# A change to a kernel

A Trainium2 kernel in raw Bass. Each change is traced through the code before it is run; then its result is given, and at the end why.

## The inputs

From the reference program:

~~~python
D_MODEL = 1024
BATCH = 1
SEQ = 256
DEPTH = 1
DEC_BATCH = 1
DEC_SEQ = 1024
PAST_LEN = 512
GRID_W = 64
D_CONV = 512
CONV_WIDTH = 31
N_HEADS_NA = 8
HEAD_DIM = 64
D_ATTN = N_HEADS_NA * HEAD_DIM
NA_ROWS_MAX = 8
NA_COLS = 16
N_EXPERTS = 16
D_EXPERT = 2048
EC_CAPACITY = 2
N_MOD = 6
EPS = 1e-6
D_IN = 2 * D_CONV + 3 * D_ATTN + 2 * D_MODEL
kernel_name = "hybrid_conformer_natten_ec_diffusion_step"
_drawn_inputs = setup_inputs
def setup_inputs(seed: int = 0) -> dict:
    key = jax.random.key(seed)
    ks = jax.random.split(key, 24)
    def nrm(k, shape, scale):
        return jax.random.normal(k, shape, jnp.float32) * scale
    L = DEPTH
    return {
        'x_prompt': nrm(ks[0], (BATCH, SEQ, D_MODEL), 1.0),
        'x_sample': nrm(ks[1], (DEC_BATCH, DEC_SEQ, D_MODEL), 1.0),
        'cache_ctx_k': nrm(ks[2], (DEC_BATCH, L, PAST_LEN, N_HEADS_NA, HEAD_DIM), 1.0),
        'cache_ctx_v': nrm(ks[3], (DEC_BATCH, L, PAST_LEN, N_HEADS_NA, HEAD_DIM), 1.0),
        'c': nrm(ks[4], (DEC_BATCH, D_MODEL), 1.0),
        'c_ctx': nrm(ks[5], (D_MODEL,), 1.0),
        'w_ada': nrm(ks[6], (L, D_MODEL, N_MOD * D_MODEL), 0.5 * D_MODEL ** -0.5),
        'b_ada': nrm(ks[7], (L, N_MOD * D_MODEL), 0.02),
        'norm1_g': 1.0 + nrm(ks[8], (L, D_MODEL), 0.02),
        'w_in': nrm(ks[9], (L, D_MODEL, D_IN), D_MODEL ** -0.5),
        'conv_dw_w': nrm(ks[10], (L, CONV_WIDTH, D_CONV), CONV_WIDTH ** -0.5),
        'conv_dw_b': nrm(ks[11], (L, D_CONV), 0.02),
        'conv_ln_g': 1.0 + nrm(ks[12], (L, D_CONV), 0.02),
        'conv_ln_b': nrm(ks[13], (L, D_CONV), 0.02),
        'w_conv_pw': nrm(ks[14], (L, D_CONV, D_MODEL), D_CONV ** -0.5),
        'na_rpb': nrm(ks[15], (L, N_HEADS_NA, 2 * NA_ROWS_MAX - 1, 2 * NA_COLS - 1), 0.1),
        'w_attn_o': nrm(ks[16], (L, D_ATTN, D_MODEL), D_ATTN ** -0.5),
        'w_out': nrm(ks[17], (L, D_MODEL, D_MODEL), D_MODEL ** -0.5),
        'norm2_g': 1.0 + nrm(ks[18], (L, D_MODEL), 0.02),
        'w_router': nrm(ks[19], (L, D_MODEL, N_EXPERTS), D_MODEL ** -0.5),
        'w_gate_e': nrm(ks[20], (L, N_EXPERTS, D_MODEL, D_EXPERT), D_MODEL ** -0.5),
        'w_up_e': nrm(ks[21], (L, N_EXPERTS, D_MODEL, D_EXPERT), D_MODEL ** -0.5),
        'w_down_e': nrm(ks[22], (L, N_EXPERTS, D_EXPERT, D_MODEL), D_EXPERT ** -0.5),
        'final_g': 1.0 + nrm(ks[23], (D_MODEL,), 0.02),
    }
def setup_inputs(seed=0):
    import zlib
    import numpy as np
    out = dict(_drawn_inputs(seed))
    spreads = {}
    factors = {'cache_ctx_k': 6.553,
     'cache_ctx_v': 5.582,
     'norm1_g': 3.104,
     'conv_dw_b': 8.0,
     'conv_ln_g': 8.0,
     'conv_ln_b': 8.0,
     'na_rpb': 174.183,
     'norm2_g': 7.209,
     'final_g': 23.729}
    for name, (base, spread) in spreads.items():
        noise = np.random.default_rng([zlib.crc32(name.encode()), seed]).standard_normal(out[name].shape)
        drawn = base * np.exp(spread * noise) if base else spread * noise
        out[name] = __import__('jax').numpy.asarray(drawn.astype(out[name].dtype))
    for name, factor in factors.items():
        out[name] = (out[name] * factor).astype(out[name].dtype)
    return out
~~~

## The kernel

This version passes the check below. Parts that the changes do not touch are left out, as marked.

~~~python
from contextlib import ExitStack
import numpy as np
import concourse.bass as bass
from concourse import mybir
ALU = mybir.AluOpType
ACT = mybir.ActivationFunctionType
F32 = mybir.dt.float32
F32R = mybir.dt.float32r
U32 = mybir.dt.uint32
AX_X = mybir.AxisListType.X
ds = bass.ds
P = 128
D = 1024
KD = D // P
TS, TP = 1024, 256
T = TS + TP
NT = T // P
GRID_W = 64
# ... lines 19 to 21 left out
KC = DC // P
TAPS = 31
PAD = TAPS // 2
DH = 64
HEADS = 8
NE = 16
DE = 2048
KE = DE // P
CAP_S, CAP_P = 2 * TS // NE, 2 * TP // NE
CAP = CAP_S + CAP_P
EPS = 1e-6
MASKED = -1e30
RPB_R, RPB_C = 15, 31
# ... lines 35 to 39 left out
CONV_AT = [0, 512, TS + 2 * PAD]
# ... lines 41 to 54 left out
def backbone(nc, A, O):
    ctx = ExitStack()
    with ctx:
        def sem(name):
            return ctx.enter_context(nc.semaphore(name))
        arena_at = -(-nc.sbuf_base // 32) * 32
        arena = ctx.enter_context(nc.sbuf_tensor("arena", [P, 53120], F32))
        def at(off, *dims):
            n = int(np.prod(dims))
            v = arena[:, off:off + n]
            if len(dims) == 1:
                return v
            names = "abcd"[:len(dims)]
            return v.rearrange(f"p ({' '.join(names)}) -> p {' '.join(names)}",
                               **{k: d for k, d in zip(names, dims)})
# ... lines 70 to 75 stand in the diff
        R = 36760
# ... lines 77 to 79 left out
        qT = at(Q, KC, T)
# ... lines 81 to 91 left out
        S = at(R + 4096, 2, 576)
# ... lines 93 to 106 left out
        m_up = [rounded_at(f"m_up{i}", 16384 + 1024 * i, KD, P) for i in range(2)]
        m_down = [rounded_at(f"m_down{i}", 18432 + 1024 * i, KD, P) for i in range(2)]
        x1 = at(R, NT, D)
# ... lines 110 to 126 stand in the diff
            v = at(C, *dims)
            C += int(np.prod(dims))
            return v
        ident, ones = const(P), const(P)
        colv = const(92)
        cs = const(KD, 32)
        csum = const(2)
        modraw, mod = const(48, 2), const(48, 2)
        A1, A2 = const(KD, 2), const(KD, 2)
# ... lines 136 to 138 left out
        eps = const(1)
        small = const(3, 16)
        marks = const(16)
        eps_zero = const(64)
        otok = const(2, P)
        mx, nmx, sums = const(2, 3), const(2), const(4, 2)
        rsum, rinv = const(4), const(4)
        lg, aff = const(NT, NE), const(NT, NE)
        gT, iT = const(2, NE), const(2, NE + 1)
        gidx, sidx = const(2), const(2)
# ... lines 149 to 155 stand in the diff
        mask = at(C + 2 * SLOTS * GRID_W, 10, GRID_W)
        gs = [at(GLU + 4096, 2, 512), at(C, 2, 512)]
        diag = at(C + D, 2, P)
# ... lines 159 to 166 left out
        sh1, sc1, g1c, sh2, sc2, g2c = (mod[:, 8 * i:8 * i + 8, :] for i in range(6))
        xhat = nc.dram_tensor("xhat", (T, D), F32, kind="Internal").ap()
        yacc = nc.dram_tensor("yacc", (T, D), F32, kind="Internal").ap()
        RP = 64
# ... lines 171 to 178 left out
        w_g = A["w_gate_e"][0].rearrange("e (k p) n -> e p k n", p=P)
        w_u = A["w_up_e"][0].rearrange("e (k p) n -> e p k n", p=P)
        w_d = A["w_down_e"][0].rearrange("e (k p) n -> e p k n", p=P)
        rows_in, dwr_in, wr_in, mask_in = (sem(n) for n in ("rows_in", "dwr_in", "wr_in", "mask_in"))
        x_in = [sem(f"x_in{tc}") for tc in range(3)]
        kraw_in, vc_in, fg_in = (sem(n) for n in ("kraw_in", "vc_in", "fg_in"))
        wo_in = [sem(f"wo_in{q}") for q in range(KD // 2)]
        ws_in = [sem(f"ws_in{i}") for i in range(4)]
        wm_in = [sem(f"wm_in{i}") for i in range(2)]
# ... lines 188 to 194 stand in the diff
        mod1_ok, mod2_ok = sem("mod1_ok"), sem("mod2_ok")
# ... lines 196 to 211 left out
        g1_diag, g1_ps, g1_ok = sem("g1_diag"), sem("g1_ps"), sem("g1_ok")
        o6_ready, o6_done, x1_ok, sq6, std6, xs6 = (sem(n) for n in ("o6_ready", "o6_done", "x1_ok", "sq6", "std6", "xs6"))
        x_in6 = sem("x_in6")
        t6_ready, t6_act, t6_dve = sem("t6_ready"), sem("t6_act"), sem("t6_dve")
        lg_ready, ex_in, ex_ok, aff_ok, aT_ready, aT_ok, topk_ok, kt_ready, kt_ok = (
            sem(n) for n in ("lg_ready", "ex_in", "ex_ok", "aff_ok", "aT_ready", "aT_ok", "topk_ok", "kt_ready", "kt_ok"))
        xhat_out, state_out, y_out = sem("xhat_out"), sem("state_out"), sem("y_out")
# ... lines 219 to 231 stand in the diff
        for i in range(TP // P):
# ... lines 233 to 280 left out
        def _(sp):
# ... lines 282 to 367 left out
            sp.wait_ge(m_done, 26)
# ... lines 369 to 382 stand in the diff
            def xhat_store(t):
                sp.wait_ge(xs6, t + 1)
                sp.dma_start(xhat[P * t:P * t + P, :], x1[:, t, :]).then_inc(xhat_out, 16)
# ... lines 386 to 390 left out
            for c in range(6):
# ... lines 392 to 418 stand in the diff
                sp.dma_start(dst, yo[:, t, :]).then_inc(y_out, 16)
            sp.wait_ge(y_out, 16 * NT)
            for tc, (_, n) in enumerate(TOK):
                sp.wait_ge(x1_out[tc], 16 * (n // P))
        @block.gpsimd
        def _(pool):
# ... lines 425 to 432 stand in the diff
            nc.gpsimd.memset(glu, 0.0).then_inc(pads, 1)
# ... lines 434 to 438 left out
            for hh in range(2):
                for par in range(2):
# ... lines 441 to 451 left out
                    for u in range(NU):
# ... lines 453 to 458 left out
                        half = slice(64 * hd, 64 * hd + 64)
# ... lines 460 to 464 left out
            def gather(e):
                pool.wait_ge(gidx_ok, e + 1)
                if not isinstance(e, int):
                    pool.wait_ge(tin_ready, e * 16)
                pool.sem_inc(pool_turn, 1)
                for i, cap in enumerate((CAP_S, CAP_P)):
# ... lines 471 to 503 stand in the diff
                    last = mm(bank[b][32 * g:32 * g + 32, 0:256], cs[:, k, :], ws[s][:, k, :], k < 4, k >= 4)
# ... lines 505 to 511 stand in the diff
                last.then_inc(ada_cols, 1)
# ... lines 513 to 717 left out
            for t in range(NT):
                last = tr(bank[3][:, NE * t:NE * t + NE], lgT[:, P * t:P * t + P], NE)
            last.then_inc(lg_ready, 1)
            pe.wait_ge(aff_ok, 1)
# ... lines 722 to 780 stand in the diff
                act.wait_ge(ada_ready, n)
                A_(modrow[:, b - 6, :], bank[b][:, 0:256], ACT.Copy).then_inc(ada_row, 1)
            def ada_copy(b, n, tile0):
                act.wait_ge(ada_cols, n)
                A_(modraw[:, ds(tile0, 2), :], bank[b][:, 256:260].rearrange("p (a c) -> p a c", c=2), ACT.Copy).then_inc(ada_copied, 1)
# ... lines 786 to 815 left out
            for g, (c, tc) in enumerate(tile_groups()):
                if g % 2 == 0:
                    t0, n = TOK[tc]
                    cnd = 1 if tc == 2 else 0
                    A_(hT[:, c, t0:t0 + n], hT[:, c, t0:t0 + n], ACT.Identity, bias=sh1[:, c, cnd:cnd + 1],
                       scale=A1[:, c, cnd:cnd + 1]).then_inc(h_act, 1)
            with act.Fori(0, 2) as i:
                for jj in range(2):
                    for tc, (t0, n) in enumerate(TOK):
# ... lines 825 to 828 left out
                        ada_steps(tc, i * 4 + (2 * jj + 8), i * 8 + (16 + 4 * jj))
            with act.Fori(0, 2) as i:
                for jj in range(2):
# ... lines 832 to 838 stand in the diff
                jj, t = divmod(n, NT)
                act.wait_ge(v_ready, n + 1)
                A_(vtok[:, t, 256 * jj:256 * jj + 256], bank[n % 6][:, 0:256], ACT.Copy).then_inc(v_done, 1)
            def squares(tc):
                t0, n = TOK[tc]
                c0 = CONV_AT[tc]
                act.wait_ge(ln_mid, 4 * (tc + 1))
                A_(sq[tc % 2][:, :, 0:n], conv[:, :, c0:c0 + n], ACT.Square).then_inc(ln_sq, 1)
# ... lines 847 to 883 left out
            with act.Fori(0, 2) as hh:
                for par in range(2):
                    hp = hh * 2 + par
                    su = hh * (2 * NU) + par * NU
                    for kind, n in plan:
                        if kind == "E":
# ... lines 890 to 893 left out
                            if u >= 4:
                                act.wait_ge(sum_ok, su + (u - 3))
                            if u >= 2:
                                act.wait_ge(tg_ready, hh * (2 * NG) + (par * NG + gprev))
# ... lines 898 to 904 stand in the diff
                                A_(Pr[:, u % 2, 0:TP], bank[SC[u % 2]][:, 0:TP], ACT.Exp, bias=nmx[:, u % 2:u % 2 + 1],
                                   accum_out=sums[:, u % 4, 1:2]).then_inc(p_ok, 1)
# ... lines 907 to 987 left out
# ... lines 988 to 1012 stand in the diff
                if t % 2:
                    act.wait_ge(sq8, t + 1)
                    A_(std[:, t - 1:t + 1], ss[:, t - 1:t + 1], ACT.Sqrt, bias=eps, scale=1.0 / D).then_inc(std8, 1)
        @block.vector
        def _(dve):
# ... lines 1018 to 1023 left out
            V_.memset(marks[:, 0:1], 0.0).then_inc(ada_copied, 2)
            V_.memset(marks[:, 1:2], 0.0).then_inc(u_free, 3)
# ... lines 1026 to 1033 stand in the diff
            V_.tensor_copy(dw, bank[5][:, 0:P].rearrange("p (k t) -> p k t", t=32)[:, :, 0:TAPS]).then_inc(dw_ok, 1)
# ... lines 1035 to 1259 left out
            rt = [0]
            def rlink(ins):
                rt[0] += 1
                ins.then_inc(router, 1)
# ... lines 1264 to 1269 stand in the diff
            dve.wait_ge(lg_ready, 1)
            lgp = bank[3][:, 0:NT * NE].rearrange("p (t e) -> p t e", e=NE)
            rlink(V_.tensor_reduce(small[:, 0, 0:NT], lgp, AX_X, ALU.max))
            V_.tensor_tensor(lg, lgp, small[:, 0, 0:NT].unsqueeze(2).to_broadcast((P, NT, NE)), ALU.subtract).then_inc(ex_in, 1)
# ... lines 1274 to 1281 left out
            idx8 = idxu.bitcast(U32)
            src = [affT[0:GP, 0:TS // 2], work[0:GP, :]]
            for r in range(CAP_S // 8):
                v8 = vals[0:GP, 8 * r:8 * r + 8]
                rlink(V_.max(v8, src[r % 2]))
                V_.max_index(idx8[0:GP, 8 * r:8 * r + 8], v8, src[r % 2])
# ... lines 1288 to 1294 stand in the diff
            early, late, early_i, late_i = (bank[5][:, GP * i + c:GP * i + c + NE] for i, c in ((0, 0), (1, 32), (2, 0), (3, 32)))
            first, apart = gT[:, 1, :], lg[:, 0, :]
            V_.tensor_copy(lg[:, 1, :], late).then_inc(router, 1)
            V_.tensor_copy(lg[:, 2, :], late_i).then_inc(router, 1)
            rt[0] += 2
            dve.wait_ge(router, rt[0])
            V_.tensor_tensor(gT[:, 0, :], early, lg[:, 1, :], ALU.max).then_inc(router, 1)
            V_.tensor_tensor(first, early, lg[:, 1, :], ALU.is_ge).then_inc(router, 1)
            rt[0] += 2
# ... lines 1304 to 1339 stand in the diff
                    dve.wait_ge(std8, t // 2 + 1)
                    V_.reciprocal(rstd[:, t:t + 2], std[:, t:t + 2]).then_inc(rinv6, 1)
                    dve.wait_ge(rinv6, t // 2 + 4)
                V_.scalar_tensor_tensor(out=yo[:, t, :], in0=yf[:, t, :], scalar=rstd[:, t:t + 1], in1=fgb,
                                        op0=ALU.mult, op1=ALU.mult).then_inc(y_ok, 1)
_OUTS = {"y_prompt": (1, TP, D), "y_sample": (1, TS, D), "state_k": (1, 1, TP, HEADS, DH), "state_v": (1, 1, TP, HEADS, DH)}
def kernel(**inputs):
# ... lines 1347 to 1351 left out
    for name, a in dict(inputs, window_masks=window_masks()).items():
        a = np.ascontiguousarray(a)
        arrays[f"in_{name}"] = a
        ins[name] = nc.dram_tensor(f"in_{name}", a.shape, mybir.dt.from_np(a.dtype), kind="ExternalInput").ap()
# ... lines 1356 to 1360 left out
~~~

## The check

Each version is built for the chip and then run in the instruction-level simulator with its race detector on. The run must end, and the outputs must be finite and agree with the reference within bounds. A version can fail by a data race, a semaphore race, a deadlock, NaN or inf, wrong values, a read of memory that it has not written, or a refusal by the build. The simulator fills memory that was never written with NaN and refuses most reads of bytes that still belong to an earlier tile.

## Change 1, to the kernel above

~~~diff
--- before.py
+++ after.py
@@ -70,6 +70,9 @@
         def rounded_at(name, off, *dims):
             v = nc.alloc_sbuf_tensor_at(name, [P, int(np.prod(dims))], F32R, offset=arena_at + 4 * off)
             return v[:, :].rearrange("p (a b) -> p a b", a=dims[0])
+        def plain_at(name, off, *dims):
+            v = nc.alloc_sbuf_tensor_at(name, [P, int(np.prod(dims))], F32, offset=arena_at + 4 * off)
+            return v[:, :].rearrange("p (a b) -> p a b", a=dims[0])
         bank = [ctx.enter_context(nc.psum_tensor(f"bank{i}", [P, 512], F32)) for i in range(8)]
         HT, CONV, GLU = 0, 10240, 15480
         Q, K, V = 21400, 26520, 31640
@@ -110,17 +113,35 @@
         g1row = at(20480, 2, D)
         mt6 = at(22528, 2, 512)
         h2T = at(K, KD, T)
-        slot = [at(4096 * i, 16, 256) for i in range(6)]
-        M7 = 26520
-        xeT = at(M7, KD, CAP)
-        hid = at(M7 + 1280, KE, CAP)
-        yT = at(M7 + 3840, KD, CAP)
-        sil = at(M7 + 5120, 2, CAP)
-        xg = at(M7 + 5440, 2, D)
-        ye = at(M7 + 7488, 2, D)
+        NG8, ND4 = DE // 256, 4
+        NCH = NG8 + ND4
+        slot = [plain_at(f"slot{i}", 4096 * i, 16, 256) for i in range(6)]
+        slot_lo = [rounded_at(f"slot_lo{i}", 4096 * i, 16, 256) for i in range(6)]
+        e_hi = [rounded_at(f"e_hi{i}", 38808 + 4096 * i, 16, 256) for i in range(2)]
+        def halves(t):
+            return t.rearrange("p (a k) n -> p a k n", a=2)
+        def wide(t):
+            return t.rearrange("p (f q) n -> p f (q n)", f=4)
+        M7 = 24576
+        g2row = at(M7, D)
+        g2p = at(M7 + 1024, 256)
+        xeT = at(M7 + 1280, KD, CAP_S)
+        xe_lo = rounded_at("xe_lo", M7 + 1280, KD, CAP_S)
+        xe_hi = rounded_at("xe_hi", M7 + 2304, KD, CAP_S)
+        xpT = at(M7 + 3328, KD, CAP_P)
+        hT_hi = rounded_at("hT_hi", M7 + 3584, KE, CAP_S)
+        hT_lo = rounded_at("hT_lo", M7 + 5632, KE, CAP_S)
+        hpT = at(M7 + 7680, KE, CAP_P)
+        hid = at(M7 + 8192, 2, 256)
+        sil = at(M7 + 8704, 2, 256)
+        pv = at(M7 + 9216, 2, P)
+        psil = at(M7 + 9472, 2, 64)
+        xg = at(M7 + 9600, 2, D)
+        ye = at(M7 + 11648, D)
+        yep = at(M7 + 12672, 256)
         yf = at(0, NT, D)
         yo = at(10240, NT, D)
-        fgb = at(R, D)
+        fgb = at(20480, D)
         C = R + 10240
         def const(*dims):
             nonlocal C
@@ -149,7 +170,8 @@
         GP = 2 * 32 + NE
         vals, valsR, idxu = const(P), const(P), const(P)
         idxf, idxfR = const(P), const(P)
-        half_off = const(1)
+        half_off, quarter = const(1), const(1)
+        iP = const(NE)
         rows, dwr = at(C, P), at(C + P, DC)
         modrow = at(C + P + DC, 2, 256)
         braw = at(C, 2, SLOTS, GRID_W)
@@ -188,7 +210,7 @@
         slot_in = [sem(f"slot_in{i}") for i in range(6)]
         bias_in, b14_ok = sem("bias_in"), sem("b14_ok")
         rpb_zero, rpb_done = sem("rpb_zero"), sem("rpb_done")
-        idents, cs_zero, csum_ok = sem("idents"), sem("cs_zero"), sem("csum_ok")
+        idents = sem("idents")
         pre = sem("pre")
         colv_ok, cs_ok, dw_ok = sem("colv_ok"), sem("cs_ok"), sem("dw_ok")
         ada_ready, ada_row, ada_cols, ada_copied = sem("ada_ready"), sem("ada_row"), sem("ada_cols"), sem("ada_copied")
@@ -219,13 +241,15 @@
         x1_out = [sem(f"x1_out{tc}") for tc in range(3)]
         lgT_ready, lgT_ok = sem("lgT_ready"), sem("lgT_ok")
         gidx_ok, gathered, tin_ready, xe_act, xe_dve = (sem(n) for n in ("gidx_ok", "gathered", "tin_ready", "xe_act", "xe_dve"))
-        gu_ready, silu_ok, hid_ok, y_ready, yT_ok = (sem(n) for n in ("gu_ready", "silu_ok", "hid_ok", "y_ready", "yT_ok"))
-        tb_ready, ye_ok, sidx_ok, scattered = sem("tb_ready"), sem("ye_ok"), sem("sidx_ok"), sem("scattered")
+        gu_ready, silu_ok, hid_ok, down_ready = (sem(n) for n in ("gu_ready", "silu_ok", "hid_ok", "down_ready"))
+        ehi_ok, elo_ok, xhi_ok, xlo_ok = sem("ehi_ok"), sem("elo_ok"), sem("xhi_ok"), sem("xlo_ok")
+        ht_ready, hhi_ok, hlo_ok = sem("ht_ready"), sem("hhi_ok"), sem("hlo_ok")
+        pr_ready, pv_ok, pt_ready, psil_ok, hp_ok = (sem(n) for n in ("pr_ready", "pv_ok", "pt_ready", "psil_ok", "hp_ok"))
+        ye_ok, sidx_ok, scattered = sem("ye_ok"), sem("sidx_ok"), sem("scattered")
         sq8, std8, y_ok = sem("sq8"), sem("std8"), sem("y_ok")
-        yf_in = [sem(f"yf_in{i}") for i in range(NT // 2)]
         pe_turn, pool_turn = sem("pe_turn"), sem("pool_turn")
-        m_free, vv_ready, e_loc, s_part, sum_ok, rinv_ok = (sem(n) for n in ("m_free", "vv_ready", "e_loc", "s_part", "sum_ok", "rinv_ok"))
-        rinv6, router, q_ok = sem("rinv6"), sem("router"), sem("q_ok")
+        m_free, vv_ready, s_part, sum_ok, rinv_ok = (sem(n) for n in ("m_free", "vv_ready", "s_part", "sum_ok", "rinv_ok"))
+        rinv6, router = sem("rinv6"), sem("router")
         UNITS = []
         for i, (r0, nr, sl) in enumerate(PAIRS):
             UNITS += [(i, r0 * GRID_W, nr, sl, hd) for hd in range(2)]
@@ -369,14 +393,14 @@
             sp.dma_start(x1[:, 0:8, :], A["x_sample"][0].rearrange("(t p) d -> p t d", p=P)).then_inc(x_in6, 16)
             sp.dma_start(x1[:, 8:10, :], A["x_prompt"][0].rearrange("(t p) d -> p t d", p=P)).then_inc(x_in6, 16)
             def expert_load(e, c):
-                s = (c + 2) % 6
-                if c < 8:
-                    sp.dma_start(slot[s][:, 0:8, :], w_g[e, :, :, 256 * c:256 * c + 256]).then_inc(slot_in[s], 16)
-                    sp.dma_start(slot[s][:, 8:16, :], w_u[e, :, :, 256 * c:256 * c + 256]).then_inc(slot_in[s], 16)
+                q = c % 6
+                if c < NG8:
+                    sp.dma_start(slot[q][:, 0:8, :], w_g[e, :, :, 256 * c:256 * c + 256]).then_inc(slot_in[q], 16)
+                    sp.dma_start(slot[q][:, 8:16, :], w_u[e, :, :, 256 * c:256 * c + 256]).then_inc(slot_in[q], 16)
                 else:
-                    n = 256 * (c - 8)
-                    sp.dma_start(slot[s][:, 8:16, :], w_d[e, :, 8:16, n:n + 256]).then_inc(slot_in[s], 16)
-                    sp.dma_start(slot[s][:, 0:8, :], w_d[e, :, 0:8, n:n + 256]).then_inc(slot_in[s], 16)
+                    f = 4 * (c - NG8)
+                    sp.dma_start(wide(slot[q])[:, 2:4, :], w_d[e, :, f + 2:f + 4, :]).then_inc(slot_in[q], 16)
+                    sp.dma_start(wide(slot[q])[:, 0:2, :], w_d[e, :, f:f + 2, :]).then_inc(slot_in[q], 16)
             def x1_store(t):
                 sp.wait_ge(x1_ok, 2 * t + 2)
                 sp.dma_start(yacc[P * t:P * t + P, :], x1[:, t, :]).then_inc(x1_out[t // 4], 16)
@@ -392,27 +416,25 @@
                 expert_load(0, c)
             for t in range(4, NT):
                 xhat_store(t)
-            sp.wait_ge(t6_ready, 24)
-            sp.wait_ge(xhat_out, 16 * NT)
-            sp.dma_start(fgb, A["final_g"].partition_broadcast(P)).then_inc(fg_in, 16)
             def second_half(e):
-                for c in range(6, 12):
-                    sp.wait_ge(gu_ready, e * 16 + 2 * (c - 5))
+                for c in range(6, NCH):
+                    sp.wait_ge(gu_ready, e * NG8 + (c - 5))
                     expert_load(e, c)
             with sp.Fori(0, NE - 1) as e:
                 second_half(e)
                 for c in range(6):
                     if c < 2:
-                        sp.wait_ge(gu_ready, e * 16 + 2 * (c + 7))
+                        sp.wait_ge(gu_ready, e * NG8 + (c + 7))
                     else:
-                        sp.wait_ge(y_ready, e * 8 + 2 * (c - 1))
+                        sp.wait_ge(down_ready, e * ND4 + (c + 3))
                     expert_load(e + 1, c)
             second_half(NE - 1)
+            sp.wait_ge(down_ready, ND4 * NE + 4)
+            sp.dma_start(fgb, A["final_g"].partition_broadcast(P)).then_inc(fg_in, 16)
             sp.wait_ge(scattered, 32 * NE)
-            sp.wait_ge(y_ready, 8 * NE)
             for i in range(NT // 2):
                 sp.dma_start(yf[:, 2 * i:2 * i + 2, :],
-                             yacc[2 * P * i:2 * P * i + 2 * P, :].rearrange("(t p) d -> p t d", p=P)).then_inc(yf_in[i], 16)
+                             yacc[2 * P * i:2 * P * i + 2 * P, :].rearrange("(t p) d -> p t d", p=P)).then_inc(slot_in[i], 16)
             for t in range(NT):
                 dst = O["y_sample"][0, P * t:P * t + P, :] if t < TS // P else O["y_prompt"][0, P * t - TS:P * t - TS + P, :]
                 sp.wait_ge(y_ok, t + 1)
@@ -425,8 +447,8 @@
             nc.gpsimd.memset(ident, 0.0).then_inc(idents, 1)
             nc.gpsimd.memset(ones, 1.0).then_inc(idents, 1)
             nc.gpsimd.memset(eps, EPS).then_inc(idents, 1)
-            nc.gpsimd.memset(cs, 0.0).then_inc(cs_zero, 1)
-            pool.wait_ge(idents, 3)
+            nc.gpsimd.memset(cs, 0.0).then_inc(idents, 1)
+            pool.wait_ge(idents, 4)
             nc.gpsimd.affine_select(out=ident, in_=ident, compare_op=ALU.not_equal, fill=1.0, base=0,
                                     pattern=[[-1, P]], channel_multiplier=1).then_inc(idents, 1)
             nc.gpsimd.memset(eps_zero[0:1, :], 0.0).then_inc(rpb_zero, 1)
@@ -471,33 +493,38 @@
                     nc.gpsimd.indirect_dma_start(
                         out=xg[0:cap, i, :], out_offset=None, in_=xhat,
                         in_offset=bass.IndirectOffsetOnAxis(ap=gidx[0:cap, i:i + 1].bitcast(U32), axis=0)).then_inc(gathered, 16)
-            gather(0)
-            with pool.Fori(0, NE) as e:
-                gather(e + 1)
-                pool.wait_ge(ye_ok, e * 4 + 4)
+            def scatter(e):
+                pool.wait_ge(ye_ok, e * 3 + 3)
                 pool.wait_ge(sidx_ok, e + 1)
                 pool.sem_inc(pool_turn, 1)
-                for i, cap in enumerate((CAP_S, CAP_P)):
-                    nc.gpsimd.indirect_dma_start(
-                        out=yacc, out_offset=bass.IndirectOffsetOnAxis(ap=sidx[0:cap, i:i + 1].bitcast(U32), axis=0),
-                        in_=ye[0:cap, i, :], in_offset=None, compute_op=ALU.add).then_inc(scattered, 16)
+                nc.gpsimd.indirect_dma_start(
+                    out=yacc, out_offset=bass.IndirectOffsetOnAxis(ap=sidx[:, 0:1].bitcast(U32), axis=0),
+                    in_=ye, in_offset=None, compute_op=ALU.add).then_inc(scattered, 16)
+                nc.gpsimd.indirect_dma_start(
+                    out=yacc.rearrange("t (n c) -> (t n) c", n=4),
+                    out_offset=bass.IndirectOffsetOnAxis(ap=sidx[:, 1:2].bitcast(U32), axis=0),
+                    in_=yep, in_offset=None, compute_op=ALU.add).then_inc(scattered, 16)
                 pool.wait_ge(scattered, e * 32 + 32)
-            pool.wait_ge(gathered, 32 * (NE + 1))
-            pool.wait_ge(scattered, 32 * NE)
+            gather(0)
+            with pool.Fori(0, NE - 1) as e:
+                gather(e + 1)
+                scatter(e)
+            scatter(NE - 1)
+            pool.wait_ge(gathered, 32 * NE)
         @block.tensor
         def _(pe):
             def mm(out, lhsT, rhs, start, stop):
                 return nc.tensor.matmul(out, lhsT, rhs, start=start, stop=stop)
             def tr(out, in_, n):
                 return nc.tensor.transpose(out, in_, ident[0:n, 0:n])
-            pe.wait_ge(idents, 4)
+            pe.wait_ge(idents, 5)
             pe.wait_ge(rows_in, 16 * 8)
             tr(bank[4][:, 0:92], rows[0:92, :], 92).then_inc(pre, 1)
             pe.wait_ge(dwr_in, 16)
             for k in range(KC):
                 last = tr(bank[5][:, 32 * k:32 * k + TAPS], dwr[0:TAPS, P * k:P * k + P], TAPS)
             last.then_inc(pre, 1)
-            pe.wait_ge(cs_ok, 2)
+            pe.wait_ge(cs_ok, 3)
             def ada(s, b):
                 for k in range(KD):
                     g = k % 4
@@ -505,7 +532,6 @@
                 last.then_inc(ada_ready, 1)
             def ada_turn(b, n):
                 pe.wait_ge(ada_row, n)
-                pe.wait_ge(csum_ok, 1)
                 for half in range(2):
                     last = mm(bank[b][:, 256 + 2 * half:258 + 2 * half], modrow[:, b - 6, P * half:P * half + P],
                               csum, True, True)
@@ -722,59 +748,112 @@
             for t in range(4):
                 last = tr(bank[0][0:GP, P * t:P * t + P], aff80[:, t, :], P)
             last.then_inc(aT_ready, 1)
+            for cnd in range(2):
+                for c in range(KD):
+                    n = cnd * KD + c
+                    pe.wait_ge(g1_diag, n + 17)
+                    if cnd == 0:
+                        last = mm(bank[6 + c // 4][:, P * (c % 4):P * (c % 4) + P], ones, diag[:, n % 2, :], True, True)
+                    else:
+                        g = 32 * (c // 2)
+                        last = mm(bank[1][g:g + 32, P * (c % 2):P * (c % 2) + P], ones[:, 0:32], diag[:, n % 2, :], True, True)
+                    last.then_inc(g1_ps, 1)
             pe.wait_ge(topk_ok, 1)
             for i, src in enumerate((vals, valsR, idxf, idxfR)):
                 last = tr(bank[5][:, GP * i:GP * i + GP], src[0:GP, :], GP)
             last.then_inc(kt_ready, 1)
-            def gathered_in(e, before):
-                pe.wait_ge(gathered, 32 * e + 32)
-                if before is not None:
-                    pe.wait_ge(hid_ok, before * 16 + 16)
+            def gathered_in(e):
+                pe.wait_ge(gathered, e * 32 + 32)
                 for c in range(KD):
-                    tr(bank[4 + c // 4][:, P * (c % 4):P * (c % 4) + P], xg[:, 0, P * c:P * c + P], P).then_inc(tin_ready, 1)
+                    tr(bank[c // 4][:, P * (c % 4):P * (c % 4) + P], xg[:, 0, P * c:P * c + P], P).then_inc(tin_ready, 1)
                 for c in range(KD):
-                    tr(bank[6][:, CAP_P * c:CAP_P * c + CAP_P], xg[0:CAP_P, 1, P * c:P * c + P], CAP_P).then_inc(tin_ready, 1)
+                    tr(bank[4][:, 256 + CAP_P * c:256 + CAP_P * c + CAP_P], xg[0:CAP_P, 1, P * c:P * c + P], CAP_P).then_inc(tin_ready, 1)
+            def prompt(e, c):
+                q = c % 6
+                pe.wait_ge(slot_in[q], e * 64 + 32 * (c // 6 + 1))
+                if c < NG8:
+                    if c == 0:
+                        pe.wait_ge(xe_dve, e * KD + KD)
+                    for k in range(KD):
+                        for g in range(4):
+                            last = mm(bank[2 + c % 2][32 * g:32 * g + 32, 0:P], xpT[:, k, :],
+                                      slot[q][:, 8 * (g // 2) + k, P * (g % 2):P * (g % 2) + P], k == 0, k == KD - 1)
+                else:
+                    f0 = 4 * (c - NG8)
+                    pe.wait_ge(hp_ok, e * NG8 + (f0 // 2 + 2))
+                    for f in range(f0, f0 + 4):
+                        for g in range(4):
+                            last = mm(bank[7][32 * g:32 * g + 32, 0:256], hpT[:, f, :],
+                                      wide(slot[q])[:, f - f0, 256 * g:256 * g + 256], f == 0, f == KE - 1)
+                last.then_inc(pr_ready, 1)
+            def three(out, x_hi, x_lo, whi, wlo, first, last):
+                mm(out, x_hi, whi, first, False)
+                mm(out, x_lo, whi, False, False)
+                return mm(out, x_hi, wlo, False, last)
+            def sample(e, c):
+                q = c % 6
+                if c < NG8:
+                    if c == 0:
+                        pe.wait_ge(xlo_ok, e + 1)
+                    if c >= 2:
+                        pe.wait_ge(hid_ok, e * NG8 + (c - 1))
+                    out = bank[c % 2].rearrange("p (a n) -> p a n", a=2)
+                    whi, wlo = halves(e_hi[c % 2]), halves(slot_lo[q])
+                    for k in range(KD):
+                        if k % 4 == 0:
+                            pe.wait_ge(elo_ok, e * (2 * NCH) + (2 * c + k // 4 + 1))
+                        last = three(out, xe_hi[:, k, :], xe_lo[:, k, :], whi[:, :, k, :], wlo[:, :, k, :], k == 0, k == KD - 1)
+                    last.then_inc(gu_ready, 1)
+                else:
+                    f0 = 4 * (c - NG8)
+                    pe.wait_ge(hlo_ok, e * NG8 + (f0 // 2 + 2))
+                    whi, wlo = wide(e_hi[c % 2]), wide(slot_lo[q])
+                    for f in range(f0, f0 + 4):
+                        if f % 2 == 0:
+                            pe.wait_ge(elo_ok, e * (2 * NCH) + (2 * c + (f - f0) // 2 + 1))
+                        for h in range(2):
+                            cols = slice(512 * h, 512 * h + 512)
+                            last = three(bank[5 + h][:, :], hT_hi[:, f, :], hT_lo[:, f, :], whi[:, f - f0, cols], wlo[:, f - f0, cols],
+                                         f == 0, f == KE - 1)
+                    last.then_inc(down_ready, 1)
+            def turn_hid(e, c):
+                pe.wait_ge(hid_ok, e * NG8 + (c + 1))
+                if c >= 1:
+                    pe.wait_ge(hlo_ok, e * NG8 + c)
+                for j in range(2):
+                    last = tr(bank[4][:, P * j:P * j + P], hid[:, c % 2, P * j:P * j + P], P)
+                last.then_inc(ht_ready, 1)
+            def turn_prompt(e, c):
+                pe.wait_ge(pv_ok, e * NG8 + (c + 1))
+                if c >= 2:
+                    pe.wait_ge(hp_ok, e * NG8 + (c - 1))
+                tr(bank[4][:, 256 + P * (c % 2):256 + P * (c % 2) + P], pv[:, c % 2, :], P).then_inc(pt_ready, 1)
+            def expert(e, last_one):
+                for c in range(NCH):
+                    if 2 <= c < NG8 + 2:
+                        turn_hid(e, c - 2)
+                    if c < NG8:
+                        turn_prompt(e, c)
+                    if c == NG8 + 1 and not last_one:
+                        pe.wait_ge(hp_ok, e * NG8 + NG8)
+                        gathered_in(e + 1)
+                    if c + 1 < NCH:
+                        prompt(e, c + 1)
+                    elif not last_one:
+                        prompt(e + 1, 0)
+                    sample(e, c)
             pe.wait_ge(kt_ok, 1)
-            gathered_in(0, None)
-            with pe.Fori(0, NE) as e:
-                pe.wait_ge(xe_act, e * 8 + 8)
-                pe.wait_ge(xe_dve, e * 8 + 8)
-                for c in range(8):
-                    s = (c + 2) % 6
-                    pe.wait_ge(slot_in[s], e * 64 + 32 * (c // 6 + 1))
-                    for ff in range(2):
-                        f = 2 * c + ff
-                        if f >= 2:
-                            pe.wait_ge(hid_ok, e * 16 + (f - 1))
-                        for half in range(2):
-                            for k in range(KD):
-                                last = mm(bank[f % 2][:, CAP * half:CAP * half + CAP], slot[s][:, 8 * half + k, P * ff:P * ff + P],
-                                          xeT[:, k, :], k == 0, k == KD - 1)
-                        last.then_inc(gu_ready, 1)
-                gathered_in(e + 1, e)
-                for c in range(8, 12):
-                    s = (c + 2) % 6
-                    pe.wait_ge(slot_in[s], e * 64 + 64)
-                    for dd in range(2):
-                        d = 2 * (c - 8) + dd
-                        if d >= 2:
-                            pe.wait_ge(yT_ok, e * 8 + (d - 1))
-                        for f in range(KE):
-                            last = mm(bank[2 + d % 2][:, 0:CAP], slot[s][:, f, P * dd:P * dd + P], hid[:, f, :], f == 0, f == KE - 1)
-                        last.then_inc(y_ready, 1)
-                pe.wait_ge(xe_act, e * 8 + 16)
-                pe.wait_ge(xe_dve, e * 8 + 16)
-                for d in range(KD):
-                    pe.wait_ge(yT_ok, e * 8 + (d + 1))
-                    tr(bank[4 + d // 4][:, P * (d % 4):P * (d % 4) + P], yT[:, d, 0:CAP_S], P)
-                    last = tr(bank[6 + d // 4][0:CAP_P, P * (d % 4):P * (d % 4) + P], yT[:, d, CAP_S:CAP], P)
-                    if d % 4 == 3:
-                        last.then_inc(tb_ready, 1)
+            pe.wait_ge(g1_ok, 7)
+            gathered_in(0)
+            prompt(0, 0)
+            with pe.Fori(0, NE - 1) as e:
+                expert(e, False)
+            expert(NE - 1, True)
         @block.scalar
         def _(act):
             A_ = nc.scalar.activation
             act.wait_ge(colv_ok, 1)
-            act.wait_ge(cs_zero, 1)
+            act.wait_ge(idents, 5)
             A_(cs[:, :, 0], colv[:, 0:KD], ACT.Silu).then_inc(cs_ok, 1)
             A_(cs[:, :, 1], colv[:, KD:2 * KD], ACT.Silu).then_inc(cs_ok, 1)
             def ada_row_copy(b, n):
@@ -832,7 +911,7 @@
                     for tc, (t0, n) in enumerate(TOK):
                         m = 3 * jj + tc
                         act.wait_ge(u_ready, i * 12 + (24 + 2 * (m + 1)))
-                        A_(qT[:, ds(i * 2 + jj, 1), t0:t0 + n].rearrange("p a n -> p (a n)"), bank[2 * tc][:, 0:n], ACT.Copy, scale=DH ** -0.5).then_inc(q_ok, 1)
+                        A_(qT[:, ds(i * 2 + jj, 1), t0:t0 + n].rearrange("p a n -> p (a n)"), bank[2 * tc][:, 0:n], ACT.Copy, scale=DH ** -0.5)
                         A_(kT[:, ds(i * 2 + jj, 1), t0:t0 + n].rearrange("p a n -> p (a n)"), bank[2 * tc + 1][:, 0:n], ACT.Copy).then_inc(qk_free, 1)
                         ada_steps(tc, i * 4 + (2 * jj + 16), i * 8 + (32 + 4 * jj))
             for n in range(20):
@@ -898,7 +977,7 @@
                             if nr:
                                 act.wait_ge(s_added, hh * (2 * LOCAL_UNITS) + (par * LOCAL_UNITS + u + 1))
                                 A_(Pr[:, u % 2, 0:nr * GRID_W], S[:, u % 2, 0:nr * GRID_W], ACT.Exp, bias=nmx[:, u % 2:u % 2 + 1],
-                                   accum_out=sums[:, u % 4, 0:1]).then_inc(e_loc, 1)
+                                   accum_out=sums[:, u % 4, 0:1])
                                 A_(Pr[:, u % 2, 576:576 + PAST], bank[SC[u % 2]][:, 0:PAST], ACT.Exp, bias=nmx[:, u % 2:u % 2 + 1],
                                    accum_out=sums[:, u % 4, 1:2]).then_inc(p_ok, 1)
                             else:
@@ -988,25 +1067,75 @@
             A_(aff, lg, ACT.Exp).then_inc(ex_ok, 1)
             act.wait_ge(aT_ready, 1)
             A_(affT[0:GP, 0:TS // 2], bank[0][0:GP, :], ACT.Copy).then_inc(aT_ok, 1)
-            def xe_leave(e):
+            for cnd in range(2):
                 for c in range(KD):
+                    n = cnd * KD + c
+                    if n >= 2:
+                        act.wait_ge(g1_ps, n + 15)
+                    A_(diag[:, n % 2, :], ident, ACT.Copy, scale=g2c[:, c, cnd:cnd + 1]).then_inc(g1_diag, 1)
+            act.wait_ge(g1_ps, 4 * KD)
+            for h in range(2):
+                A_(g2row[:, 512 * h:512 * h + 512], bank[6 + h][:, :], ACT.Copy).then_inc(g1_ok, 1)
+            A_(g2p, bank[1][:, 0:256], ACT.Copy).then_inc(g1_ok, 1)
+            def xe_leave(e, c0, c1):
+                for c in range(c0, c1):
                     act.wait_ge(tin_ready, e * 16 + 8)
-                    A_(xeT[:, c, 0:CAP_S], bank[4 + c // 4][:, P * (c % 4):P * (c % 4) + P], ACT.Identity,
+                    A_(xeT[:, c, :], bank[c // 4][:, P * (c % 4):P * (c % 4) + P], ACT.Identity,
                        bias=sh2[:, c, 0:1], scale=A2[:, c, 0:1]).then_inc(xe_act, 1)
-            xe_leave(0)
-            with act.Fori(0, NE) as e:
-                for f in range(KE):
-                    act.wait_ge(gu_ready, e * 16 + (f + 1))
-                    if f >= 2:
-                        act.wait_ge(hid_ok, e * 16 + (f - 1))
-                    A_(sil[:, f % 2, :], bank[f % 2][:, 0:CAP], ACT.Silu).then_inc(silu_ok, 1)
-                xe_leave(e + 1)
-                for d in range(KD):
-                    act.wait_ge(y_ready, e * 8 + (d + 1))
-                    A_(yT[:, d, 0:CAP_S], bank[2 + d % 2][:, 0:CAP_S], ACT.Copy, scale=g2c[:, d, 0:1])
-                    A_(yT[:, d, CAP_S:CAP], bank[2 + d % 2][:, CAP_S:CAP], ACT.Copy, scale=g2c[:, d, 1:2]).then_inc(yT_ok, 1)
+            def xe_round(e):
+                act.wait_ge(xe_act, e * KD + KD)
+                A_(xe_hi, xeT, ACT.Copy).then_inc(xhi_ok, 1)
+            def weight_round(e, c, h):
+                q = c % 6
+                act.wait_ge(slot_in[q], e * 64 + 32 * (c // 6 + 1))
+                if c < NG8:
+                    rows4 = slice(4 * h, 4 * h + 4)
+                    A_(halves(e_hi[c % 2])[:, :, rows4, :], halves(slot[q])[:, :, rows4, :], ACT.Copy).then_inc(ehi_ok, 1)
+                else:
+                    A_(e_hi[c % 2][:, 8 * h:8 * h + 8, :], slot[q][:, 8 * h:8 * h + 8, :], ACT.Copy).then_inc(ehi_ok, 1)
+            def prompt_copy(e, c):
+                act.wait_ge(pr_ready, e * NCH + (c + 1))
+                A_(pv[:, c % 2, :], bank[2 + c % 2][:, 0:P], ACT.Copy).then_inc(pv_ok, 1)
+            def expert(e, last_one):
+                for c in range(NCH):
+                    if 1 <= c <= NG8:
+                        act.wait_ge(gu_ready, e * NG8 + c)
+                        A_(sil[:, (c - 1) % 2, :], bank[(c - 1) % 2][:, 0:256], ACT.Silu).then_inc(silu_ok, 1)
+                    if 2 <= c < NG8 + 2:
+                        act.wait_ge(ht_ready, e * NG8 + (c - 1))
+                        A_(hT_hi[:, 2 * c - 4:2 * c - 2, :], bank[4][:, 0:256].rearrange("p (a n) -> p a n", a=2), ACT.Copy).then_inc(hhi_ok, 1)
+                    if c < NG8:
+                        act.wait_ge(pt_ready, e * NG8 + (c + 1))
+                        o = 256 + P * (c % 2)
+                        A_(psil[:, c % 2, :], bank[4][:, o:o + 64], ACT.Silu).then_inc(psil_ok, 1)
+                    if c == 0:
+                        act.wait_ge(down_ready, e * ND4 + 4)
+                    elif c > NG8:
+                        act.wait_ge(down_ready, e * ND4 + (c - NG8 + 4))
+                    en, cn = (e, c + 1) if c + 1 < NCH else (e + 1, 0)
+                    if cn or not last_one:
+                        weight_round(en, cn, 0)
+                        if cn < NG8:
+                            prompt_copy(en, cn)
+                        weight_round(en, cn, 1)
+                    if not last_one:
+                        if c == NG8 + 1:
+                            xe_leave(e + 1, 0, 4)
+                        if c == NG8 + 2:
+                            xe_leave(e + 1, 4, KD)
+                            xe_round(e + 1)
+            act.wait_ge(xhat_out, 16 * NT)
+            weight_round(0, 0, 0)
+            weight_round(0, 0, 1)
+            A_(marks[:, 10:11], eps, ACT.Copy).then_inc(down_ready, 4)
+            xe_leave(0, 0, KD)
+            xe_round(0)
+            prompt_copy(0, 0)
+            with act.Fori(0, NE - 1) as e:
+                expert(e, False)
+            expert(NE - 1, True)
             for t in range(NT):
-                act.wait_ge(yf_in[t // 2], 16)
+                act.wait_ge(slot_in[t // 2], 64 * NE + 16)
                 if t:
                     act.wait_ge(sq8, t)
                 A_(affT_scr, yf[:, t, :], ACT.Square, accum_out=ss[:, t:t + 1]).then_inc(sq8, 1)
@@ -1026,8 +1155,8 @@
             V_.memset(marks[:, 2:3], 0.0).then_inc(m_free, 2)
             V_.memset(marks[:, 9:10], 0.0).then_inc(m_done, 2)
             V_.memset(marks[:, 8:9], 0.0).then_inc(qk_free, 3)
-            dve.wait_ge(idents, 4)
-            V_.tensor_reduce(csum, ident.rearrange("p (g c) -> p c g", c=32)[:, 0:2, :], AX_X, ALU.add).then_inc(csum_ok, 1)
+            dve.wait_ge(idents, 5)
+            V_.tensor_reduce(csum, ident.rearrange("p (g c) -> p c g", c=32)[:, 0:2, :], AX_X, ALU.add).then_inc(cs_ok, 1)
             dve.wait_ge(pre, 1)
             V_.tensor_copy(colv, bank[4][:, 0:92]).then_inc(colv_ok, 1)
             dve.wait_ge(pre, 2)
@@ -1264,6 +1393,9 @@
                 dve.wait_ge(router, rt[0])
             V_.memset(aff80, -1.0).then_inc(router, 1)
             V_.memset(half_off[0:32, :], 0.0).then_inc(router, 1)
+            for g in range(4):
+                V_.memset(quarter[32 * g:32 * g + 32, :], float(g)).then_inc(router, 1)
+            rt[0] += 4
             V_.memset(half_off[32:64, :], float(TS // 2)).then_inc(router, 1)
             rt[0] += 3
             rlink(V_.memset(half_off[64:GP, :], float(TS)))
@@ -1288,7 +1420,10 @@
                 if r < CAP_S // 8 - 1:
                     rlink(V_.match_replace(src[1 - r % 2], v8, src[r % 2], -1.0))
             rlink(V_.tensor_copy(valsR[0:GP, :], vals[0:GP, ::-1]))
-            V_.tensor_scalar(idxf[0:GP, :], idx8[0:GP, :], half_off[0:GP, :], None, ALU.add)
+            rlink(V_.tensor_scalar(idxf[0:GP, :], idx8[0:GP, :], half_off[0:GP, :], None, ALU.add))
+            for t in (vals, idxf):
+                V_.tensor_copy(t[64:GP, CAP_P:P].rearrange("p (a n) -> p a n", n=CAP_P),
+                               t[64:GP, 0:CAP_P].unsqueeze(1).to_broadcast((NE, 3, CAP_P)))
             V_.tensor_scalar(idxfR[0:GP, :], idx8[0:GP, ::-1], half_off[0:GP, :], None, ALU.add).then_inc(topk_ok, 1)
             dve.wait_ge(kt_ready, 1)
             iTu = iT.rearrange("p a n -> p (a n)").bitcast(U32).rearrange("p (a n) -> p a n", a=2)
@@ -1304,36 +1439,85 @@
             rlink(V_.tensor_tensor(apart, early_i, lg[:, 2, :], ALU.subtract))
             rlink(V_.tensor_tensor(apart, apart, first, ALU.mult))
             rlink(V_.tensor_tensor(iTu[:, 0, 0:NE], apart, lg[:, 2, :], ALU.add))
-            V_.tensor_copy(gT[0:CAP_P, 1, :], bank[5][0:CAP_P, 64:GP])
-            V_.tensor_copy(iTu[0:CAP_P, 1, 0:NE], bank[5][0:CAP_P, 2 * GP + 64:3 * GP])
-            V_.tensor_copy(iTu[:, 0, NE:NE + 1], iTu[:, 0, 0:1])
-            rlink(V_.tensor_copy(iTu[0:CAP_P, 1, NE:NE + 1], bank[5][0:CAP_P, 2 * GP + 64:2 * GP + 65]))
+            V_.tensor_copy(gT[:, 1, :], bank[5][:, 64:GP])
+            iPu = iP.bitcast(U32)
+            V_.tensor_scalar(iPu, bank[5][:, 2 * GP + 64:3 * GP], 4.0, quarter, ALU.mult, ALU.add)
+            rlink(V_.tensor_copy(iTu[0:CAP_P, 1, 0:NE], bank[5][0:CAP_P, 2 * GP + 64:3 * GP]))
             V_.memset(marks[:, 7:8], 0.0).then_inc(kt_ok, 1)
             gu32, su32 = gidx.bitcast(U32), sidx.bitcast(U32)
-            def column(dst, e, done):
-                V_.tensor_copy(dst[:, 0:1], iTu[:, 0, ds(e, 1)])
-                V_.tensor_copy(dst[0:CAP_P, 1:2], iTu[0:CAP_P, 1, ds(e, 1)]).then_inc(done, 1)
-            def xe_leave(e):
+            def gather_column(e):
+                V_.tensor_copy(gu32[:, 0:1], iTu[:, 0, ds(e, 1)])
+                V_.tensor_copy(gu32[0:CAP_P, 1:2], iTu[0:CAP_P, 1, ds(e, 1)]).then_inc(gidx_ok, 1)
+            def scatter_column(e):
+                V_.tensor_copy(su32[:, 0:1], iTu[:, 0, ds(e, 1)])
+                V_.tensor_copy(su32[:, 1:2], iPu[:, ds(e, 1)]).then_inc(sidx_ok, 1)
+            def prompt_rows(e):
                 dve.wait_ge(tin_ready, e * 16 + 16)
                 for c in range(KD):
-                    V_.tensor_scalar(xeT[:, c, CAP_S:CAP], bank[6][:, CAP_P * c:CAP_P * c + CAP_P], A2[:, c, 1:2], sh2[:, c, 1:2],
+                    V_.tensor_scalar(xpT[:, c, :], bank[4][:, 256 + CAP_P * c:256 + CAP_P * c + CAP_P], A2[:, c, 1:2], sh2[:, c, 1:2],
                                      ALU.mult, ALU.add).then_inc(xe_dve, 1)
-            column(gu32, 0, gidx_ok)
-            xe_leave(0)
-            with dve.Fori(0, NE) as e:
-                dve.wait_ge(gathered, e * 32 + 32)
-                column(gu32, e + 1, gidx_ok)
-                for f in range(KE):
-                    dve.wait_ge(silu_ok, e * 16 + (f + 1))
-                    V_.tensor_tensor(hid[:, f, :], bank[f % 2][:, CAP:2 * CAP], sil[:, f % 2, :], ALU.mult).then_inc(hid_ok, 1)
-                dve.wait_ge(gathered, e * 32 + 64)
-                column(su32, e, sidx_ok)
-                xe_leave(e + 1)
+            def xe_rest(e):
+                dve.wait_ge(xhi_ok, e + 1)
+                V_.tensor_tensor(xe_lo, xeT, xe_hi.bitcast(F32), ALU.subtract).then_inc(xlo_ok, 1)
+            def weight_rest(e, c):
+                q = c % 6
+                dve.wait_ge(pr_ready, e * NCH + (c + 1))
                 for h in range(2):
-                    dve.wait_ge(tb_ready, e * 2 + (h + 1))
-                    V_.tensor_scalar(ye[:, 0, 512 * h:512 * h + 512], bank[4 + h][:, :], gT[:, 0, ds(e, 1)], None, ALU.mult).then_inc(ye_ok, 1)
-                    V_.tensor_scalar(ye[0:CAP_P, 1, 512 * h:512 * h + 512], bank[6 + h][0:CAP_P, :], gT[0:CAP_P, 1, ds(e, 1)], None,
-                                     ALU.mult).then_inc(ye_ok, 1)
+                    dve.wait_ge(ehi_ok, e * (2 * NCH) + (2 * c + h + 1))
+                    if c < NG8:
+                        rows4 = slice(4 * h, 4 * h + 4)
+                        V_.tensor_tensor(halves(slot_lo[q])[:, :, rows4, :], halves(slot[q])[:, :, rows4, :],
+                                         halves(e_hi[c % 2])[:, :, rows4, :].bitcast(F32), ALU.subtract).then_inc(elo_ok, 1)
+                    else:
+                        rows8 = slice(8 * h, 8 * h + 8)
+                        V_.tensor_tensor(slot_lo[q][:, rows8, :], slot[q][:, rows8, :], e_hi[c % 2][:, rows8, :].bitcast(F32),
+                                         ALU.subtract).then_inc(elo_ok, 1)
+            def expert(e, last_one):
+                if not last_one:
+                    dve.wait_ge(gathered, e * 32 + 32)
+                    gather_column(e + 1)
+                for c in range(NCH):
+                    if 1 <= c <= NG8:
+                        dve.wait_ge(silu_ok, e * NG8 + c)
+                        V_.tensor_tensor(hid[:, (c - 1) % 2, :], bank[(c - 1) % 2][:, 256:512], sil[:, (c - 1) % 2, :],
+                                         ALU.mult).then_inc(hid_ok, 1)
+                    if 2 <= c < NG8 + 2:
+                        dve.wait_ge(hhi_ok, e * NG8 + (c - 1))
+                        V_.tensor_tensor(hT_lo[:, 2 * c - 4:2 * c - 2, :], bank[4][:, 0:256].rearrange("p (a n) -> p a n", a=2),
+                                         hT_hi[:, 2 * c - 4:2 * c - 2, :].bitcast(F32), ALU.subtract).then_inc(hlo_ok, 1)
+                    if c < NG8:
+                        dve.wait_ge(psil_ok, e * NG8 + (c + 1))
+                        o = 256 + P * (c % 2) + 64
+                        V_.tensor_tensor(hpT[:, 2 * c:2 * c + 2, :], bank[4][:, o:o + 64].rearrange("p (a n) -> p a n", a=2),
+                                         psil[:, c % 2, :].rearrange("p (a n) -> p a n", a=2), ALU.mult).then_inc(hp_ok, 1)
+                    if c == NG8 + 1 and not last_one:
+                        prompt_rows(e + 1)
+                    if c == NG8 + 2:
+                        if not last_one:
+                            dve.wait_ge(gathered, e * 32 + 64)
+                        else:
+                            dve.wait_ge(scattered, 32 * e)
+                        scatter_column(e)
+                    if c == NG8 + 3 and not last_one:
+                        xe_rest(e + 1)
+                    if c + 1 < NCH:
+                        weight_rest(e, c + 1)
+                    elif not last_one:
+                        weight_rest(e + 1, 0)
+                dve.wait_ge(down_ready, e * ND4 + 8)
+                for h in range(2):
+                    cols = slice(512 * h, 512 * h + 512)
+                    V_.scalar_tensor_tensor(out=ye[:, cols], in0=bank[5 + h][:, :], scalar=gT[:, 0, ds(e, 1)], in1=g2row[:, cols],
+                                            op0=ALU.mult, op1=ALU.mult).then_inc(ye_ok, 1)
+                V_.scalar_tensor_tensor(out=yep, in0=bank[7][:, 0:256], scalar=gT[:, 1, ds(e, 1)], in1=g2p,
+                                        op0=ALU.mult, op1=ALU.mult).then_inc(ye_ok, 1)
+            gather_column(0)
+            prompt_rows(0)
+            weight_rest(0, 0)
+            xe_rest(0)
+            with dve.Fori(0, NE - 1) as e:
+                expert(e, False)
+            expert(NE - 1, True)
             dve.wait_ge(fg_in, 16)
             for t in range(NT):
                 if t % 2 == 0:
~~~

### Trace

1. The hunks in order.
   - Layout: slots are aliased as F32 and F32R, `e_hi` is at 38808, and M7 moves to 24576 with new buffers. `fgb` moves to 20480. Consts `quarter` and `iP` are added.
   - Semaphores: `cs_zero`, `csum_ok`, `q_ok`, `e_loc` and `yf_in` are removed. Many expert semaphores are added.
   - SP: slot index `c % 6`, new down-weight rows, new waits, late `fgb`.
   - Pool: four idents memsets, a scatter of quarter rows, the loop split at NE-1.
   - PE: idents 5, cs_ok 3, g2 broadcasts into banks 6, 7 and 1, a new expert pipeline on banks 0 to 7.
   - ACT: idents 5, g2 rows, rounding and transposed copies.
   - DVE: csum on cs_ok, quarter indices, replicated prompt picks, remainders and final scaling.

2. Space. Slots end at 24576. Then g2row reaches 25600, g2p 25856, xeT/xe_lo 26880, xe_hi 27904, xpT 28160, hT_hi 30208, hT_lo 32256, hpT 32768, hid 33280, sil 33792, pv 34048, psil 34176, xg 36224, ye 37248 and yep 37504. x1 starts at R = 36760, so ye, yep and `e_hi` (38808 to 47000) lie over x1. ACT runs `act.wait_ge(xhat_out, 16 * NT)` before the first `weight_round`, and ye comes later through ACT and PE. The overlap closes. The const growth is 17 words.

3. Startup counts. idents: four memsets plus the affine_select give 5. cs_ok: two ACT increments and one DVE increment give 3, and csum sits behind that third one. `ada_turn` follows `pe.wait_ge(cs_ok, 3)` on the same queue, so its lost wait is covered.

4. The g2 rows. The waits n+17 and n+15 imply 16 earlier increments. For n=2, `g1_ps` 17 means the first new matmul is done, so diag[0] is free. For n=15 it is 30. For prompt, c=2g and 2g+1 fill quadrant g, 256 columns, which matches yep. `g1_ok` 7 is 4 earlier plus 3. Whether `diag` shares words with top-k scratch depends on lines 159 to 166, which are left out.

5. Quarter indices. Is `iPu` right on all 128 partitions? `vals` and `idxf` rows 64:80 get columns 0:32 repeated three times after `valsR` was linked. The transposes then give token j at partition 32g+j. 4*idx+g with idx at most 1279 gives at most 5119, inside the 5120 rows of the view. Rows are unique in one DMA, which the Trainium skill's DMA page requires for accumulation.

6. Slots and loads. c=6 reloads slot 0 after gu_ready 8e+1, when sample 0 is done. Next-expert c=0 waits 8e+7, and c=2 waits down_ready 4e+5, where ACT's marker gave 4. Each slot gains 64 per expert, so `64 * NE + 16` for yf is right. `fgb` waits 68, the last down group. No reuse precedes its readers.

7. In-place halves. Does `slot_lo` overwrite weights that the full-precision prompt matmul still needs? `weight_rest` waits `pr_ready` 12e+c+1, which is the prompt matmul for that c, and both `ehi_ok` halves. PE waits `elo_ok` 12*2e+2c+1 and +2. For `e_hi[(c+1)%2]` ACT first waits for sample c-1: gu_ready 8e+c, or down_ready 4e+4 at c=0 and 4e+7 at c=11. These hold. `xe_lo` over xeT is written after `xhi_ok`, element by element.

8. Deadlock trips. At c=0 of e=0, PE needs pv_ok 1, which ACT gives after `prompt(0, 0)`. Then `prompt(0, 1)` runs and sample 0 needs elo 1 and 2 plus xlo 1. ACT at c=0 needs pt_ready 1 and pr_ready 2, both issued before sample 0. At c=9, PE needs gathered 32e+64. Pool's gather(e+1) precedes scatter(e), and of the scatters only needs those up to scatter(e-1). At c=11, sample needs hlo 8e+8, made in DVE's trip 9. The final expert drops the next-expert waits and uses `scattered` 32*15 instead. No cycle is visible.

9. Scatter buffers. `sidx` is rewritten after gathered 32e+64, and gather(e+1) was issued only after Pool waited scattered 32e. ye follows on DVE. Closed.

10. PSUM banks 2, 3, 5, 6, 7. prompt c+1 follows turn_prompt(c)'s pv_ok wait, so its bank (last used by c-1) has been copied out. Banks 5 and 6 restart for e+1 after hlo counts that DVE reaches only past ye(e). Bank 7 is guarded the same way by hp_ok. Four 32-row outputs are separate quadrants, so their start flags do not collide.

11. Banks 0 and 1. Silu reads columns 0:256 and DVE reads 256:512 only after `silu_ok`. The refill at c=9 follows hid_ok 8e+8. Closed.

12. Bank 4. It now carries hid transposes in 0:256 and prompt transposes in 256:512. Can engines be in it together? Take c=2. `turn_hid(e, 0)` ends with `ht_ready`, and PE goes straight to `turn_prompt(e, 2)`, which waits pv_ok 8e+3 and hp_ok 8e+1. The pv_ok count came from ACT's trip 1, and the hp_ok count from DVE's trip 0. Neither is behind ACT's hT_hi read of trip 2. So PE writes bank 4 columns 256:384, partitions 0 to 127, with nothing ordering that against ACT reading columns 0:256, which `ht_ready` releases.

13. The same bank has a second pair. After hhi_ok, DVE reads 0:256 for hT_lo, while ACT goes on to the psil Silu in 256:320 with only pt_ready to wait for. Neither awaits the other. At c=9 `gathered_in(e + 1)` writes 256:512 after hp_ok 8e+8, but no hhi or hlo wait for group 7 precedes it.

14. Do disjoint columns help? The Trainium skill's PSUM page says two engines in one bank and quadrant collide even at disjoint columns, reads against reads included, and that the guard must be by bank and quadrant. All four quadrants are shared here. Byte-wise the halves are properly guarded (hlo for 0:256, hp for 256:512), so a tracker of bytes alone would see no fault.

15. Values follow the reference on paper: three products per sample weight, full precision for prompt, gates and g2 applied once at ye. The forecast is a bank conflict in bank 4, met in the first expert near c=2. The finding rests on the detector judging PSUM by bank. With bytes alone the version would probably run through.

Verdict before the run: it fails with a data race (chance of passing: 46 in 100).

### Result

The version failed with a data race.

~~~text
PsumBankConflict: PSUM bank conflict (core 0): PE WRITE(bank4) and the earlier DVE READ(bank4) both use PSUM bank 4, partitions 0-31, and nothing orders them: the earlier instruction is DVE instruction #1250 and engine PE is only synchronized with DVE instructions through #1247.
Prior Instruction I-10744 : DVE TensorTensor wait:S[psil_ok]>=R[DVE_tmp_10741] out=[dt.float32@arena_set+32256:[[53120, 128], [1, 64]]] in=[dt.float32@bank4_set+320:[[512, 128], [1, 64]], dt.float32@arena_set+34048:[[53120, 128], [1, 64]]] op=AluOpType.mult  update:S[hp_ok]++1
Current Instruction I-5111 :  PE Matmult wait:S[pv_ok]>=R[PE_tmp_5108] out=[dt.float32@bank4_set+384:[[512, 128], [1, 128]]] in=[dt.float32@arena_set+47000:[[53120, 128], [1, 128]], dt.float32@arena_set+33920:[[53120, 128], [1, 128]]] start_tensor_calc=True stop_tensor_calc=True is_transpose=True tile_size=(128, 128) tile_position=(0, 0)  update:S[pt_ready]++1
~~~

## Trying a fix

Steps 12 to 14 named bank 4 and the per-bank rule, but the reported pair is a new one. `turn_prompt(e, 1)` writes columns 384:512 (`pt_ready`) while DVE reads columns 320:384 for the c=0 product that raises `hp_ok`. PE waits only for `pv_ok` there; its `hp_ok` wait starts at c=2 and counts c-1, so it protects bytes two groups back, not the bank. The line writing `bank[4][:, 256 + P * (c % 2)...` sets it off. The hid transposes share that bank, as does `gathered_in`. A repair must leave every bank one ordered chain. Banks 2 and 3 have columns 128:512 unused and already alternate with c, so the prompt transposes fit behind their own copies, bank 2 takes the gathered prompt rows, and bank 4 keeps only hid. `prompt` then needs the `hp_ok` wait.

~~~diff
--- before.py
+++ after.py
@@ -768,5 +768,5 @@
                     tr(bank[c // 4][:, P * (c % 4):P * (c % 4) + P], xg[:, 0, P * c:P * c + P], P).then_inc(tin_ready, 1)
                 for c in range(KD):
-                    tr(bank[4][:, 256 + CAP_P * c:256 + CAP_P * c + CAP_P], xg[0:CAP_P, 1, P * c:P * c + P], CAP_P).then_inc(tin_ready, 1)
+                    tr(bank[2][:, 256 + CAP_P * c:256 + CAP_P * c + CAP_P], xg[0:CAP_P, 1, P * c:P * c + P], CAP_P).then_inc(tin_ready, 1)
             def prompt(e, c):
                 q = c % 6
@@ -775,4 +775,6 @@
                     if c == 0:
                         pe.wait_ge(xe_dve, e * KD + KD)
+                    if c >= 2:
+                        pe.wait_ge(hp_ok, e * NG8 + (c - 1))
                     for k in range(KD):
                         for g in range(4):
@@ -826,7 +828,5 @@
             def turn_prompt(e, c):
                 pe.wait_ge(pv_ok, e * NG8 + (c + 1))
-                if c >= 2:
-                    pe.wait_ge(hp_ok, e * NG8 + (c - 1))
-                tr(bank[4][:, 256 + P * (c % 2):256 + P * (c % 2) + P], pv[:, c % 2, :], P).then_inc(pt_ready, 1)
+                tr(bank[2 + c % 2][:, P:2 * P], pv[:, c % 2, :], P).then_inc(pt_ready, 1)
             def expert(e, last_one):
                 for c in range(NCH):
@@ -1107,6 +1107,5 @@
                     if c < NG8:
                         act.wait_ge(pt_ready, e * NG8 + (c + 1))
-                        o = 256 + P * (c % 2)
-                        A_(psil[:, c % 2, :], bank[4][:, o:o + 64], ACT.Silu).then_inc(psil_ok, 1)
+                        A_(psil[:, c % 2, :], bank[2 + c % 2][:, P:P + 64], ACT.Silu).then_inc(psil_ok, 1)
                     if c == 0:
                         act.wait_ge(down_ready, e * ND4 + 4)
@@ -1455,5 +1454,5 @@
                 dve.wait_ge(tin_ready, e * 16 + 16)
                 for c in range(KD):
-                    V_.tensor_scalar(xpT[:, c, :], bank[4][:, 256 + CAP_P * c:256 + CAP_P * c + CAP_P], A2[:, c, 1:2], sh2[:, c, 1:2],
+                    V_.tensor_scalar(xpT[:, c, :], bank[2][:, 256 + CAP_P * c:256 + CAP_P * c + CAP_P], A2[:, c, 1:2], sh2[:, c, 1:2],
                                      ALU.mult, ALU.add).then_inc(xe_dve, 1)
             def xe_rest(e):
@@ -1488,6 +1487,5 @@
                     if c < NG8:
                         dve.wait_ge(psil_ok, e * NG8 + (c + 1))
-                        o = 256 + P * (c % 2) + 64
-                        V_.tensor_tensor(hpT[:, 2 * c:2 * c + 2, :], bank[4][:, o:o + 64].rearrange("p (a n) -> p a n", a=2),
+                        V_.tensor_tensor(hpT[:, 2 * c:2 * c + 2, :], bank[2 + c % 2][:, P + 64:2 * P].rearrange("p (a n) -> p a n", a=2),
                                          psil[:, c % 2, :].rearrange("p (a n) -> p a n", a=2), ALU.mult).then_inc(hp_ok, 1)
                     if c == NG8 + 1 and not last_one:
~~~

Each prompt bank now runs matmul, `pv_ok`, transpose, `pt_ready`, `psil_ok`, `hp_ok`, matmul. `prompt(e, c)` waits for the product of c-2, made in DVE's trip c-2, so no cycle arises. Bank 2 is free for gathered rows after `hp_ok` 8e+8, and `xe_dve` closes them before `prompt(e + 1, 0)`. Bank 4 is ordered by `hhi_ok` and `hlo_ok`. No space changes. The remaining risk is a later fault that the early stop hid, in rounding, the scatter or the tail. Chance of passing: 77 in 100.

The patched version passed the check.

The pass confirms that moving the prompt transposes and gathered rows out of bank 4 removes the reported conflict; the patched version was not run on a chip. It cures the fault. The new wait makes `prompt(e, c)`, from c=2, wait for the product of c-2; before, PE's queue had waited only for products up to that of c-3, besides `pv_ok`. Another place is `turn_prompt`, `turn_hid` and `gathered_in`, with waits that order all of bank 4. The gathered-row hunk was not tested alone.

## Why change 1 failed

The rule is the Trainium skill's PSUM page: guard by bank and quadrant, not by address. In the expert loop before the change, PE wrote banks 4 to 7 only after `xe_act` and `xe_dve`, or after `hid_ok`, had closed the earlier reads.

On a chip the skill page gives `PSUM_COLLISION` and wrong read data if the two accesses overlap in time; no chip run was made.

The trace in hindsight. Step 12 decided it: bank 4 shared by halves that are guarded only by column. It named another pair, PE against ACT's hT_hi read at c=2, and missed the reported one.

Step 15 placed the conflict near c=2; the reported write is `turn_prompt` at c=1.

The result settles step 15's doubt: the detector judges by bank and partitions, at disjoint columns. The further pairs in steps 12 and 13 follow from the code but were not shown by the run. The patched version has none of them: bank 4 holds the hid transposes alone, and the gathered prompt rows go to bank 2.

Step 4 (the earlier `g1_ok` and `g1_diag` counts, and whether `diag` shares words with other scratch) rested on left-out lines.

To carry over. When two streams share one PSUM bank, check every access of one engine against the other engines' accesses to the same bank and quadrant, whatever the columns and reads against reads included. Check also the first trips, where a reuse wait such as `if c >= 2` is skipped.
